# A change to a kernel

A Trainium2 kernel in Tile. Each change is traced through the code before it is run; then its result is given, and at the end why.

## The inputs

From the reference program:

~~~python
D_MODEL = 1024
BATCH = 1
SEQ = 512
DEPTH = 2
N_MIXERS = 2
DN_HEADS = 8
DN_HEAD_DIM = 128
DN_INNER = DN_HEADS * DN_HEAD_DIM
DN_CONV = 4
DN_CHUNK = 64
DN_IN_COLS = 4 * DN_INNER + 2 * DN_HEADS
CV_WIDTH = 31
MEM_LEN = 256
XA_HEADS = 4
XA_HEAD_DIM = D_MODEL // XA_HEADS
D_FF = 4 * D_MODEL
N_DN_LAYERS = (DEPTH + 1) // 2
N_CV_LAYERS = DEPTH // 2
RMS_EPS = 1e-6
LN_EPS = 1e-5
kernel_name = "hybrid_deltanet_conformer_xattn_trunk"
_drawn_inputs = setup_inputs
def setup_inputs(seed: int = 0) -> dict:
    key = jax.random.key(seed)
    ks = jax.random.split(key, 32)
    f32 = jnp.float32
    def nrm(k, shape, scale):
        return jax.random.normal(k, shape, f32) * scale
    def gain(k, shape):
        return 1.0 + 0.02 * jax.random.normal(k, shape, f32)
    dt = jax.random.uniform(ks[6], (N_DN_LAYERS, DN_HEADS), f32, 1e-3, 1e-1)
    return {
        "x": jax.random.normal(ks[0], (BATCH, SEQ, D_MODEL), f32),
        "mem": jax.random.normal(ks[1], (BATCH, MEM_LEN, D_MODEL), f32),
        "dn_norm": gain(ks[2], (N_DN_LAYERS, D_MODEL)),
        "dn_w_in": nrm(ks[3], (N_DN_LAYERS, D_MODEL, DN_IN_COLS), D_MODEL ** -0.5),
        "dn_w_conv": nrm(ks[4], (N_DN_LAYERS, DN_CONV, 3 * DN_INNER), DN_CONV ** -0.5),
        "dn_a_log": jnp.log(jax.random.uniform(ks[5], (N_DN_LAYERS, DN_HEADS), f32, 1.0, 16.0)),
        "dn_dt_bias": dt + jnp.log(-jnp.expm1(-dt)),
        "dn_out_norm": gain(ks[7], (N_DN_LAYERS, DN_HEAD_DIM)),
        "dn_w_out": nrm(ks[8], (N_DN_LAYERS, DN_INNER, D_MODEL), DN_INNER ** -0.5),
        "cv_norm": gain(ks[9], (N_CV_LAYERS, D_MODEL)),
        "cv_w_pw1": nrm(ks[10], (N_CV_LAYERS, D_MODEL, 2 * D_MODEL), D_MODEL ** -0.5),
        "cv_b_pw1": nrm(ks[11], (N_CV_LAYERS, 2 * D_MODEL), 0.02),
        "cv_w_dw": nrm(ks[12], (N_CV_LAYERS, CV_WIDTH, D_MODEL), CV_WIDTH ** -0.5),
        "cv_b_dw": nrm(ks[13], (N_CV_LAYERS, D_MODEL), 0.02),
        "cv_ln_g": gain(ks[14], (N_CV_LAYERS, D_MODEL)),
        "cv_ln_b": nrm(ks[15], (N_CV_LAYERS, D_MODEL), 0.02),
        "cv_w_pw2": nrm(ks[16], (N_CV_LAYERS, D_MODEL, D_MODEL), D_MODEL ** -0.5),
        "cv_b_pw2": nrm(ks[17], (N_CV_LAYERS, D_MODEL), 0.02),
        "xa_norm": gain(ks[18], (DEPTH, D_MODEL)),
        "xa_mem_norm": gain(ks[19], (DEPTH, D_MODEL)),
        "xa_w_q": nrm(ks[20], (DEPTH, D_MODEL, D_MODEL), D_MODEL ** -0.5),
        "xa_w_kv": nrm(ks[21], (DEPTH, D_MODEL, 2 * D_MODEL), D_MODEL ** -0.5),
        "xa_w_o": nrm(ks[22], (DEPTH, D_MODEL, D_MODEL), D_MODEL ** -0.5),
        "mlp_norm": gain(ks[23], (DEPTH, D_MODEL)),
        "mlp_w_up": nrm(ks[24], (DEPTH, D_MODEL, D_FF), D_MODEL ** -0.5),
        "mlp_w_down": nrm(ks[25], (DEPTH, D_FF, D_MODEL), D_FF ** -0.5),
        "final_norm": gain(ks[26], (D_MODEL,)),
    }
def setup_inputs(seed=0):
    import zlib
    import numpy as np
    out = dict(_drawn_inputs(seed))
    spreads = {}
    factors = {'dn_norm': 2.832,
     'dn_out_norm': 4.828,
     'cv_norm': 7.231,
     'cv_b_pw1': 7.209,
     'cv_b_dw': 3.95,
     'cv_ln_g': 6.89,
     'cv_ln_b': 7.95,
     'cv_b_pw2': 4.931,
     'xa_norm': 8.0,
     'xa_mem_norm': 8.0,
     'final_norm': 2.812}
    for name, (base, spread) in spreads.items():
        noise = np.random.default_rng([zlib.crc32(name.encode()), seed]).standard_normal(out[name].shape)
        drawn = base * np.exp(spread * noise) if base else spread * noise
        out[name] = __import__('jax').numpy.asarray(drawn.astype(out[name].dtype))
    for name, factor in factors.items():
        out[name] = (out[name] * factor).astype(out[name].dtype)
    return out
~~~

## The kernel

This version passes the check below. Parts that the changes do not touch are left out, as marked.

~~~python
from contextlib import ExitStack
import concourse.bass as bass
import concourse.tile as tile
from concourse import mybir
from concourse.masks import make_identity
from concourse._compat import with_exitstack
F32 = mybir.dt.float32
F32R = mybir.dt.float32r
AF = mybir.ActivationFunctionType
ALU = mybir.AluOpType
AX = mybir.AxisListType
P = 128
NT = 512
NTAP = 5
KT = 8
EPS = 1e-6
LN_EPS = 1e-5
_VECS = ["dn_norm", "cv_norm", "xa_norm0", "xa_norm1", "xa_mem0", "xa_mem1", "mlp_norm0", "mlp_norm1",
         "ln_g", "ln_b", "b_pw2", "b_dw"]
OFF = {n: 8 * i for i, n in enumerate(_VECS)}
_o = 8 * len(_VECS)
OFF["b_pw1"] = _o
# ... lines 23 to 29 left out
NPRM = _o
NVEC = 8 * len(_VECS)
@with_exitstack
def tile_trunk(ctx, tc, xT, memT, prm_d, adt_d, bdw_d, tap_d, fin_d, w_ab, w_kq, w_v, w_z, w_dno, w_pw1, w_pw2,
               w_q, w_k, w_vv, w_o, w_up, w_dn, yT):
    nc = tc.nc
    pe, act, dve, pool = nc.tensor, nc.scalar, nc.vector, nc.gpsimd
    cp = ctx.enter_context(tc.tile_pool(name="cp", bufs=1))
    wp = ctx.enter_context(tc.tile_pool(name="wp", bufs=2))
    fsp = ctx.enter_context(tc.tile_pool(name="fsp", bufs=3))
    up = ctx.enter_context(tc.tile_pool(name="up", bufs=NSLOT))
    sp = ctx.enter_context(tc.tile_pool(name="sp", bufs=13))
    psp = ctx.enter_context(tc.tile_pool(name="psp", bufs=8, space=bass.MemoryType.PSUM))
    cnt = [0]
    def nm(s):
        cnt[0] += 1
        return f"{s}_{cnt[0]}"
    def slot(dt=F32, s="u", shape=(P, NT)):
        return up.tile(list(shape), dt, tag="u", name=nm(s))
    def psum(s="ps"):
        return psp.tile([P, NT], F32, tag="ps", name=nm(s))
    def small(n, s="sm"):
        return sp.tile([P, n], F32, tag="sm", name=nm(s))
    def const(shape, s, dt=F32):
        return cp.tile(list(shape), dt, tag=s, name=s)
    def tt(e, o, a, b, op):
        return e.tensor_tensor(out=o, in0=a, in1=b, op=op)
    def stt(o, a, s, b, op0, op1):
        return dve.scalar_tensor_tensor(out=o, in0=a, scalar=s, in1=b, op0=op0, op1=op1)
    def ts(e, o, a, s1, op0, s2=None, op1=None):
        if op1 is None:
            e.tensor_scalar(out=o, in0=a, scalar1=s1, scalar2=None, op0=op0)
        else:
            e.tensor_scalar(out=o, in0=a, scalar1=s1, scalar2=s2, op0=op0, op1=op1)
    def c4(t):
        return t.rearrange("p (c i) -> p c i", c=4)
    def over_i(t4, n=P):
        return t4.unsqueeze(2).to_broadcast([P, t4.shape[1], n])
    def over_c(t, n=4):
        return t.unsqueeze(1).to_broadcast([P, n, t.shape[1]])
    prm = const([P, NPRM], "prm")
    def pc(name, i=0):
        return prm[:, OFF[name] + i:OFF[name] + i + 1]
    def load_x(then=None):
        r = []
        for t in range(KT):
            h = slot(s="x")
            nc.sync.dma_start(out=h, in_=xT[t * P:(t + 1) * P, :])
            r.append(h)
            if then and t in then:
                then[t]()
        return r
    nc.sync.dma_start(out=prm[:, 0:NVEC], in_=prm_d[:, 0:NVEC])
    raw0 = wp.tile([P, 1024], F32, tag="raw", name="raw0", bufs=NRAW)
    def piece(e, i):
        e.dma_start(out=raw0[:, i * 256:(i + 1) * 256], in_=w_kq[0][:, i * 256:(i + 1) * 256])
    piece(act, 0)
    wab = slot(s="wab")[:, 0:P]
    xin = load_x({0: lambda: nc.sync.dma_start(out=wab, in_=w_ab), 2: lambda: piece(nc.sync, 2), 4: lambda: piece(nc.sync, 3)})
    adt = const([P, 16], "adt")
    ident = const([P, P], "ident")
    make_identity(nc, ident)
    ones = const([P, P], "ones")
    pool.memset(ones, 1.0)
    warm = psum("warm")
    for i in range(WARM):
        pe.matmul(warm[:, 0:P], ones, ones, start=True, stop=True)
    tri_le = const([P, P], "tri_le")
    pool.affine_select(out=tri_le, in_=ones, pattern=[[1, P]], compare_op=ALU.is_ge, fill=0.0,
                       base=0, channel_multiplier=-1)
    tri_gt = const([P, P], "tri_gt")
    pool.affine_select(out=tri_gt, in_=ones, pattern=[[-1, P]], compare_op=ALU.is_gt, fill=0.0,
                       base=0, channel_multiplier=1)
    ident_r = const([P, P], "ident_r", F32R)
    act.copy(ident_r, ident)
    piece(act, 1)
    later = const([P, P], "later", F32R)
    ts(pool, later, tri_le, 1.0, ALU.subtract, 1e30, ALU.mult)
    tri_mid = const([P, P], "tri_mid")
    ts(pool, tri_mid, tri_le, tri_le[:, 63:64], ALU.subtract)
    ind = const([P, 4], "ind")
    headm = const([P, 8], "headm")
    eps_rms = const([P, 1], "eps_rms")
    pool.memset(eps_rms, EPS)
    eps_ln = const([P, 1], "eps_ln")
    pool.memset(eps_ln, LN_EPS)
    order, srcs = [], {}
    def plan(key, src, n=2):
        srcs[key] = src
        for hf in range(n):
            order.append((key, hf))
    def plan_kv(layer, lo=0, hi=8):
        for i in range(lo, hi):
            if i < 4:
                plan(("K", layer, i), w_k[layer, i])
            else:
                plan(("V", layer, i - 4), w_vv[layer, i - 4])
    def plan_x(layer):
        for h in range(4):
            plan(("xq", layer, h), w_q[layer, h])
        for h in range(4):
            plan(("xo", layer, h), w_o[layer, h])
    def plan_mlp(layer, last=False):
        for kind, g in MLP_ORDER:
            if last and (kind, g) == ("dn", 3):
                break
            for i in range(4):
                plan((kind, layer, g * 4 + i), (w_up if kind == "up" else w_dn)[layer, g * 4 + i])
    for kind, gq in DN_ORDER:
        for i in range(2):
            j = gq * 2 + i
# ... lines 141 to 157 left out
    plan_x(1)
    plan_mlp(1, True)
    ws = {"next": 0, "split": 0, "load": 1, "raw": {0: raw0}, "hl": {}}
    def wload():
        u = ws["load"]
        key, hf = order[u]
        ws["load"] += 1
        raw = wp.tile([P, 1024], F32, tag="raw", name=nm("raw"), bufs=NRAW)
        nc.sync.dma_start(out=raw, in_=srcs[key][:, hf * 1024:(hf + 1) * 1024])
        ws["raw"][u] = raw
    def wsplit():
# ... lines 169 to 173 left out
        h = wp.tile([P, 1024], F32R, tag="wh", name=nm("wh"), bufs=NW)
        lo = wp.tile([P, 1024], F32R, tag="wl", name=nm("wl"), bufs=NW)
        ins = [act.copy(h, raw)]
        if u < 4:
            tc.keep_in_program_order(ins[0])
        (kind, i, *j), hf = order[u]
        gp = kind == "pw1" and 2 * i + hf > 6 or j and kind == "K" and i == 1 and hf == 0
        ins.append(tt(pool if gp else dve, lo, raw, h.bitcast(F32), ALU.subtract))
        if not gp:
            ws["ins"] = ins[1]
# ... lines 184 to 186 left out
    def wnext(key, hf):
        i = ws["next"]
        assert order[i] == (key, hf), (order[i], key, hf)
        while ws["load"] < min(i + NRAW + 2, len(order)):
            wload()
        while ws["split"] < min(i + (NW if i > 1 else 1 + i), len(order)):
            wsplit()
        ws["next"] += 1
        return ws["hl"].pop(i)
    def mm3(ps, wk, xk, first, last):
        (wh, wl), (xh, xl) = wk, xk
        pe.matmul(ps, wh, xh, start=first, stop=False)
        pe.matmul(ps, wh, xl, start=False, stop=False)
        pe.matmul(ps, wl, xh, start=False, stop=last)
    def wk(w, k):
        c = slice(k * P, (k + 1) * P)
        return w[0][:, c], w[1][:, c]
    def proj(w, xs, ps, k0=0, k1=KT):
        for k in range(k0, k1):
            mm3(ps, wk(w, k), xs[k], k == 0, k == KT - 1)
    def halves(key, hf, xs, reg, name, cut=4):
        st = {}
        def first():
            st["w"] = wnext(key, hf)
            reg[name] = psum("h")
            proj(st["w"], xs, reg[name], 0, cut)
        return [first, lambda: proj(st["w"], xs, reg[name], cut, 8)]
    def proj_moving(w, hf, q, xs, pss, cs_=None):
        for c, ps in enumerate(pss):
            if cs_ is not None and c not in cs_:
                continue
            cs = slice(c * P, (c + 1) * P)
            for kk in range(2):
                k = q * 4 + hf * 2 + kk
                xh, xl = xs[k]
                s = slice(kk * 512, (kk + 1) * 512)
                pe.matmul(ps, xh[:, cs], w[0][:, s], start=k == 0, stop=False)
                pe.matmul(ps, xh[:, cs], w[1][:, s], start=False, stop=False)
                pe.matmul(ps, xl[:, cs], w[0][:, s], start=False, stop=k == KT - 1)
    def split(src, s):
        h = slot(F32R, s + "h")
        act.copy(h, src)
        lo = slot(F32R, s + "l")
        tt(dve, lo, src, h.bitcast(F32), ALU.subtract)
        return h, lo
    urgent = []
    def run(mains, sides):
        last = max(int(k[0]) for k in sides) + 1
        for i in range(max(len(mains), last)):
            low = ws.get("ins")
            if i < len(mains):
                mains[i]()
            with ExitStack() as stack:
                if low is not None and i > FENCE:
                    stack.enter_context(tc.issue_after(low.ins))
                for k in sorted(k for k in sides if k[0] == i):
                    for f in sides[k]:
                        urgent.clear()
                        f()
                        if urgent and i > FENCE:
                            stack.enter_context(tc.issue_after(urgent[-1].ins))
    class Sides(dict):
        def at(self, i, rank, f, *a):
            self.setdefault((i, rank), []).append(lambda: f(*a))
    def diag2(v, n):
        vh = sp.tile([P, n], F32R, tag="sm", name=nm("vh"))
        dve.tensor_copy(vh, v)
        vl = small(n, "vl")
        tt(dve, vl, v, vh.bitcast(F32), ALU.subtract)
        r = []
        for x in (vh.bitcast(F32), vl):
            d = slot(F32R, "dg")[:, 0:n * P]
            tt(dve, d.rearrange("p (c i) -> p c i", c=n), over_c(ident, n), over_i(x), ALU.mult)
            r.append(d)
        return r
    def spread2(ps, dg):
        for i in range(2):
            pe.matmul(ps, later, dg[i], start=i == 0, stop=i == 1)
    def root_table():
        tc.keep_in_program_order(act.activation(small(1), eps_ln, AF.Sqrt))
    class Norm:
        def __init__(self, gname, eng=None, two=True):
            self.eng, self.two = eng or pool, two
            self.g, self.acc, self.xs, self.n = gname, None, [], 0
        def add(self, t, h):
            self.parts(t, h)
            self.square(h)
        def parts(self, t, h, pin=lambda i: i):
            xh = slot(F32R, "xh")
            pin(act.activation(xh, h, AF.Copy, scale=pc(self.g, t)))
            xl = slot(F32R, "xl")
            pin(stt(xl, h, pc(self.g, t), xh.bitcast(F32), ALU.mult, ALU.subtract))
            self.xs.append((xh, xl))
        def square(self, h):
            sq = slot(s="sq")
            ins = act.activation(sq, h, AF.Square)
            self.n += 1
            if self.acc is None:
                self.acc = sq
            else:
                tt(dve if self.n == KT else self.eng, self.acc, self.acc, sq, ALU.add)
            return ins
        def stat(self):
            ps = psum("ssq")
            for c in range(4):
                cs = slice(c * P, (c + 1) * P)
                ins = pe.matmul(ps[:, c:c + 1], self.acc[:, cs], ones[:, 0:1], start=True, stop=True)
                if not self.two:
                    tc.keep_in_program_order(ins)
            sd = small(4, "sd")
            act.activation(sd, ps[:, 0:4], AF.Sqrt, bias=eps_rms, scale=1.0 / 1024)
            self.tok = small(4, "rstd")
            dve.reciprocal(self.tok, sd)
            if self.two:
                self.dg = diag2(self.tok, 4)
                return
            self.dg = slot(s="dg")
            tt(dve, c4(self.dg), over_c(ident), over_i(self.tok), ALU.mult)
        def spread(self):
            ps2 = psum("rb")
            if self.two:
                spread2(ps2, self.dg)
            else:
                pe.matmul(ps2, ones, self.dg, start=True, stop=True)
            self.rb = slot(s="rb")
            act.copy(self.rb, ps2)
    def keepc(n, s):
        return cp.tile([P, n], F32, tag=s, name=s)
    def hcv(t, gq, c):
        return t.rearrange("p (h c) -> p h c", c=4)[:, 4 * gq:4 * gq + 4, c]
    class DeltaNet:
        def __init__(self, norm):
            self.n, self.xs = norm, norm.xs
            for n, s in ((64, "abt"), (32, "beta"), (32, "g"), (96, "egd"), (32, "sek"), (32, "nk"),
                         (32, "s_all"), (32, "sdec"), (32, "s_neg"), (32, "sdec_neg"), (32, "ssq"), (4, "tok")):
                setattr(self, s, keepc(n, s))
            self.V = cp.tile([P, P], F32R, tag="gsum", name="gsum")
            self.L = {}
            for s in ("DtM", "KT", "Kt", "Ai", "QT", "BT", "U", "VT", "VB", "Z", "OG", "ps", "M"):
                setattr(self, s, {})
            self.DB, self.fs = {}, {}
            self.S = [None, None]
        def gates(self):
# ... lines 330 to 334 left out
            for c in range(4):
                pe.transpose(ps_t[:, c * 32:(c + 1) * 32], ab[0:32, c * P:(c + 1) * P], ident[0:32, 0:32])
            abt, beta, g = self.abt, self.beta, self.g
            abp = ps_t[:, 0:128].rearrange("p (c x) -> p x c", c=4)
# ... lines 339 to 341 left out
            def hc3(t):
                return t.rearrange("p (h c) -> p h c", c=4)
# ... lines 344 to 347 left out
            y = small(32)
            act.activation(y, nx, AF.Exp)
            e1 = small(32)
            act.activation(e1, abt[:, 0:32], AF.Exp, scale=-1.0)
            ea = small(8)
            act.activation(ea, adt[:, 0:8], AF.Exp)
            den = small(32)
            ts(dve, den, y, 2.0, ALU.add)
            rc = small(32)
            dve.reciprocal(rc, den)
# ... lines 358 to 361 left out
            p = small(32)
            ts(dve, p, s2, 1.0 / 15, ALU.mult)
            for n in (13, 11, 9, 7, 5, 3):
                stt(p, p, 1.0 / n, s2, ALU.add, ALU.mult)
            lg = small(32)
            stt(lg, p, 1.0, s_, ALU.add, ALU.mult)
            mx = small(32)
            ts(dve, mx, xx, 0.0, ALU.max)
            spl = small(32)
            stt(spl, lg, -2.0, mx, ALU.mult, ALU.subtract)
            tt(dve, hc3(g), hc3(spl), over_i(ea, 4), ALU.mult)
            self.grep = slot(s="grep")[:, 0:P]
            dve.tensor_copy(self.grep.rearrange("p (a x) -> p a x", a=4), over_c(g))
            e2 = small(32)
            ts(dve, e2, e1, 1.0, ALU.add)
            dve.reciprocal(beta, e2)
        def decay_const(self, gq):
            if gq == 0:
                tc.keep_in_program_order(dve.tensor_reduce(out=ind, in_=ident.rearrange("p (x c) -> p c x", c=4),
                                                           op=ALU.add, axis=AX.X))
                hx = small(32)
                dve.tensor_reduce(out=hx, in_=ident.rearrange("p (x c) -> p x c", c=4), op=ALU.add, axis=AX.X)
                dve.tensor_reduce(out=headm, in_=hx.rearrange("p (a h) -> p h a", h=8), op=ALU.add, axis=AX.X)
                self.R = slot(F32R, "R")
                pool.tensor_copy(c4(self.R)[64:128], over_i(ind)[64:128])
            self.L[gq] = slot(F32R, "L")
            pool.tensor_copy(c4(self.L[gq])[0:64], over_i(headm[:, 4 * gq:4 * gq + 4])[0:64])
        def decay_sums(self):
            ps = psum("ct")
            pe.matmul(ps[:, 0:P], self.grep, tri_mid, start=True, stop=True)
            v = self.V
            act.copy(v, ps[:, 0:P])
            for a in (1, 3):
                rs = slice(32 * a, 32 * a + 32)
                tt(dve, v[rs], ps[rs, 0:P], v[rs].bitcast(F32), ALU.subtract)
            urgent.append(tt(dve, c4(self.R)[0:64], over_c(v.bitcast(F32))[0:64], over_i(ind)[0:64], ALU.mult))
        def decay_in(self, gq):
            urgent.append(stt(c4(self.L[gq])[64:128], over_c(self.V.bitcast(F32))[64:128], -1.0,
                over_i(headm[:, 4 * gq:4 * gq + 4])[64:128], ALU.mult, ALU.mult))
        def decay(self, hs):
            if 0 in hs:
                ps_g = psum("gsum")
                pe.matmul(ps_g[:, 0:32], ones, self.g, start=True, stop=True)
                pe.matmul(ps_g[:, 32:64], tri_gt, self.g, start=True, stop=True)
                pe.matmul(ps_g[:, 64:96], tri_le, self.g, start=True, stop=True)
                act.activation(self.egd, ps_g[:, 0:96], AF.Exp)
            for h in hs:
                ps = psum("dt")
                pe.matmul(c4(ps), ident_r, over_c(later), start=True, stop=False)
                pe.matmul(ps, self.L[h // 4][:, h % 4 * P:h % 4 * P + P], self.R, start=False, stop=True)
                dt = slot(s="dt")
                act.activation(dt, ps, AF.Exp)
                self.DtM[h] = dt
        def conv_raw(self, ps):
            raw = wp.tile([P, 542], F32, tag="cv", name=nm("cv"), bufs=NCV)
            pool.memset(raw[:, 0:3], 0.0)
            tt(dve, raw[:, 3:515], ps, self.n.rb, ALU.mult)
            return raw
        def conv_taps(self, raw, ti, npool):
            w = [pc("w_conv", ti * 4 + j) for j in range(4)]
            a = slot(s="cva")
            act.activation(a, raw[:, 0:512], AF.Copy, scale=w[0])
            for j in range(1, 4):
                if j <= npool:
                    b = slot(s="cvq")
                    act.activation(b, raw[:, j:j + 512], AF.Copy, scale=w[j])
                    tt(pool, a, a, b, ALU.add)
                else:
                    stt(a, raw[:, j:j + 512], w[j], a, ALU.mult, ALU.add)
            return a
        def silu(self, d, key):
            act.activation(d[key], d[key], AF.Silu)
        def ev_k(self, h):
            self.KT[h] = self.conv_taps(self.conv_raw(self.ps.pop(("k", h))), 8 + h, CONV_K)
        def ev_q(self, h):
            self.M["q", h] = self.conv_taps(self.conv_raw(self.ps.pop(("q", h))), h, CONV_Q)
        def k2(self, h):
            hc = slice(h * 4, h * 4 + 4)
            gq = h // 4
            kT = self.KT[h]
            ps = psum("kt")
            for c in range(4):
                pe.transpose(ps[:, c * P:(c + 1) * P], kT[:, c * P:(c + 1) * P], ident)
            psg = psum("G")
            for c in range(4):
                cs = slice(c * P, (c + 1) * P)
                pe.matmul(psg[:, cs], kT[:, cs], kT[:, cs], start=True, stop=True)
            sqk = slot(s="sqk")
            act.activation(sqk, ps, AF.Square)
            kt = slot(s="kt")
            act.copy(kt, ps)
            self.Kt[h] = kt
            bt0 = self.BT[h] = slot(s="bt")
            tt(dve, bt0, psg, self.DtM[h], ALU.mult)
            ssk = small(4)
            dve.tensor_reduce(out=ssk, in_=c4(sqk), op=ALU.add, axis=AX.X)
            ts(dve, self.sek[:, hc], ssk, EPS, ALU.add)
            rk = small(4)
            dve.reciprocal(rk, self.sek[:, hc])
            tt(dve, self.s_all[:, hc], rk, self.beta[:, hc], ALU.mult)
            tt(pool, c4(bt0), c4(bt0), over_i(self.s_all[:, hc]), ALU.mult)
        def q2(self, h):
            hc = slice(h * 4, h * 4 + 4)
            kT, qT = self.KT[h], self.M.pop(("q", h))
            ps = psum("ai")
            for c in range(4):
                cs = slice(c * P, (c + 1) * P)
                pe.matmul(ps[:, cs], kT[:, cs], qT[:, cs], start=True, stop=True)
            sqq = slot(s="sqq")
            act.activation(sqq, qT, AF.Square)
# ... lines 472 to 476 left out
        def q3(self, h):
            hc = slice(h * 4, h * 4 + 4)
            sqq = self.M.pop(("sqq", h))
            ps = psum("ssq")
            for c in range(4):
                pe.matmul(ps[:, c:c + 1], sqq[:, c * P:(c + 1) * P], ones[:, 0:1], start=True, stop=True)
            ts(dve, self.ssq[:, hc], ps[:, 0:4], EPS, ALU.add, EPS * P, ALU.mult)
        def fs_in(self, h):
            gq, bt, n = h // 4, c4(self.BT[h]), h % 4 * 4
            if gq not in self.DB:
                self.DB[gq] = fsp.tile([P, 1024], F32, tag="fs", name=nm("DB"))
                pool.memset(self.DB[gq], 0.0)
            db = self.DB[gq].rearrange("p (i n) -> p i n", n=32)
            for b in range(4):
                bs = slice(32 * b, 32 * b + 32)
                (dve.tensor_copy if gq else act.copy)(db[bs, :, n:n + 4], bt[bs, :, bs].rearrange("p c i -> p i c"))
        def fs_begin(self, gq):
            X = fsp.tile([P, 1024], F32, tag="fs", name=nm("X"))
            pool.memset(X, 0.0)
            pool.memset(X[:, 0:1024:33], 1.0)
            FT = fsp.tile([P, 1024], F32, tag="fs", name=nm("FT"))
            dve.transpose(out=FT, in_=self.DB.pop(gq))
            self.fs[gq] = FT, X
        def fs_steps(self, gq, j0, j1):
            B3, X3 = [t.rearrange("p (i j) -> p i j", j=32) for t in self.fs[gq]]
            for j in range(j0, min(j1, 31)):
                n, w = 31 - j, j + 1
                tmp = slot(s="fst")
                t3 = tmp[:, 0:n * w].rearrange("p (i j) -> p i j", j=w)
                tt(dve, t3, B3[:, w:32, j:w].to_broadcast([P, n, w]),
                   X3[:, j:w, 0:w].to_broadcast([P, n, w]), ALU.mult)
                tt(dve, X3[:, w:32, 0:w], X3[:, w:32, 0:w], t3, ALU.subtract)
        def fs_end(self, gq):
            t = fsp.tile([P, 1024], F32, tag="fs", name=nm("UB"))
            dve.transpose(out=t, in_=self.fs[gq][-1])
            self.fs[gq] = t.rearrange("p (i n) -> p n i", n=32)
        def mg_pre(self, h):
            u0, bt = slot(s="u0"), self.BT.pop(h)
            pool.memset(u0, 0.0)
            for b in range(4):
                bs = slice(32 * b, 32 * b + 32)
                pool.memset(c4(bt)[bs, :, bs], 0.0)
            self.M[h] = u0, bt
        def mg_a(self, h):
            (u0, bt), n = self.M[h], slice(h % 4 * 4, h % 4 * 4 + 4)
            for b in range(4):
                bs = slice(32 * b, 32 * b + 32)
                (act.copy if b % 2 else dve.tensor_copy)(c4(u0)[bs, :, bs], self.fs[h // 4][bs, n, :])
            x0 = slot(s="x0")
            dve.transpose(out=x0, in_=u0)
            self.M[h] = u0, x0, bt
        def mg_w(self, h):
            u0, x0, bt = self.M[h]
            ps = psum("mg")
            for c in range(4):
                pe.matmul(c4(ps)[:, c, 0:96], bt[:, c * P:(c + 1) * P], c4(x0)[:, c, 0:96], start=True, stop=True)
            w = slot(s="w")
            act.activation(c4(w)[:, :, 0:96], c4(ps)[:, :, 0:96], AF.Copy, scale=-1.0)
            self.M[h] = u0, u0, w, 1
        def mg_y(self, h):
# ... lines 537 to 541 left out
            for c in range(4):
                pe.matmul(c4(ps)[0:r, c, cs], c4(w)[k, c, 0:r], c4(y)[k, c, cs], start=True, stop=True)
            if n < 3:
                y = slot(s="y")
                act.copy(c4(y)[0:r, :, 32 * n + 32:128], c4(ps)[0:r, :, 32 * n + 32:128])
            tt(dve, c4(u0)[0:r, :, cs], c4(u0)[0:r, :, cs], c4(ps)[0:r, :, cs], ALU.add)
            self.M[h] = u0, y, w, n + 1
        def mg_end(self, h):
            self.mg_y(h)
            self.U[h] = self.M.pop(h)[0]
        def ev_v(self, h):
            self.M["v", h] = self.conv_raw(self.ps.pop(("v", h)))
        def tap_v(self, h):
            self.VT[h] = self.conv_taps(self.M.pop(("v", h)), 16 + h, CONV_V[h])
        def norm_k(self, gq):
            hs = slice(16 * gq, 16 * gq + 16)
            act.activation(self.nk[:, hs], self.sek[:, hs], AF.Sqrt)
            tt(dve, self.sdec[:, hs], self.s_all[:, hs], self.egd[:, 32 + 16 * gq:48 + 16 * gq], ALU.mult)
            for a, b in ((self.s_neg, self.s_all), (self.sdec_neg, self.sdec)):
                act.activation(a[:, hs], b[:, hs], AF.Copy, scale=-1.0)
        def v2(self, gq, c):
            ps = psum("vt")
            for i in range(4):
                pe.transpose(ps[:, i * P:(i + 1) * P], self.VT[4 * gq + i][:, c * P:(c + 1) * P], ident)
            vb = slot(s="vb")
            tt(dve, c4(vb), c4(ps), over_i(hcv(self.nk, gq, c)), ALU.mult)
            self.VB[gq, c] = vb
        def mm_z(self, gq, u, half):
            q, hf = u // 2, u % 2
            if u == 0 and half == 0:
                self.ps["z"] = [psum("z") for _ in range(4)]
            if half == 0:
                self.M["wz"] = wnext(("z", gq * 2 + q), hf)
            proj_moving(self.M["wz"], hf, q, self.xs, self.ps["z"], (0, 1) if half == 0 else (2, 3))
        def ev_z(self, gq):
            for c in range(4):
                z = slot(s="z")
                act.activation(z, self.ps["z"][c], AF.Silu, scale=self.tok[:, c:c + 1])
                self.Z[gq, c] = z
        def rec(self, gq, c, step):
# ... lines 582 to 584 left out
            M = self.M
            def egt(h):
                return self.egd[:, 64 + 4 * h + c:65 + 4 * h + c]
            if step == 0:
                r = self.VB[gq, c]
                if c > 0:
                    ps = psum("kS")
                    for i, h, isl in hs:
                        pe.matmul(ps[:, isl], self.KT[h][:, cs], self.S[gq][:, isl], start=True, stop=True)
                    r = slot(s="r")
                    for i, h, isl in hs:
                        urgent.append(stt(r[:, isl], ps[:, isl], egt(h), self.VB[gq, c][:, isl], ALU.mult, ALU.subtract))
                    if c < 3:
                        Se = slot(s="Se")
                        for i, h, isl in hs:
                            act.activation(Se[:, isl], self.S[gq][:, isl], AF.Copy, scale=egl[:, 4 * h + c:4 * h + c + 1])
                        M["Se"] = Se
                M["r"] = r
            elif step == 1:
                ps = psum("vn")
                for i, h, isl in hs:
                    pe.matmul(ps[:, isl], self.U[h][:, cs], M["r"][:, isl], start=True, stop=True)
                if c < 3:
                    M["vnd"] = vnd = slot(s="vnd")
                    urgent.append(tt(dve, c4(vnd), c4(ps), over_i(hcv(self.sdec_neg if c else self.sdec, gq, c)), ALU.mult))
                M["vn"] = vn = slot(s="vn")
                for i, h, isl in hs:
                    act.activation(vn[:, isl], ps[:, isl], AF.Copy,
                                   scale=(self.s_neg if c else self.s_all)[:, 4 * h + c:4 * h + c + 1])
            else:
                S0 = self.S[gq]
                if c < 3:
                    ps = psum("S")
                    for i, h, isl in hs:
                        pe.matmul(ps[:, isl], self.Kt[h][:, cs], M["vnd"][:, isl], start=True, stop=True)
                    S1 = slot(s="S")
                    if c == 0:
                        act.copy(S1, ps)
                    else:
                        urgent.append(tt(dve, S1, M["Se"], ps, ALU.add))
                    self.S[gq] = S1
                o = None
                if c > 0:
                    ps = psum("qS")
                    for i, h, isl in hs:
                        pe.matmul(ps[:, isl], self.QT[h][:, cs], S0[:, isl], start=True, stop=True)
                    o = slot(s="oq")
                    for i, h, isl in hs:
                        act.activation(o[:, isl], ps[:, isl], AF.Copy, scale=egt(h))
                pso = psum("o")
                for i, h, isl in hs:
                    pe.matmul(pso[:, isl], self.Ai[h][:, cs], M["vn"][:, isl], start=True, stop=True)
                M["o", gq, c] = pso, o
        def o_gate(self, gq, c):
# ... lines 639 to 651 left out
        def o_norm(self, gq):
            me = small(16)
            stt(me.rearrange("p (c h) -> p c h", h=4), self.M.pop(("ms", gq)).rearrange("p (c h) -> p c h", h=4), 1.0 / P,
                self.ssq[:, 16 * gq:16 * gq + 16].rearrange("p (h c) -> p c h", c=4), ALU.mult, ALU.add)
            sd = small(16)
            tc.keep_in_program_order(act.activation(sd, me, AF.Sqrt))
            rc = small(16)
            dve.reciprocal(rc, sd)
            for c in range(4):
                og = c4(self.OG[gq, c])
                tt(dve if c == 3 else pool, og, og, over_i(rc[:, 4 * c:4 * c + 4]), ALU.mult)
        def head_out(self, h):
            ps = psum("ogT")
            for c in range(4):
                cs = slice(c * P, (c + 1) * P)
                pe.transpose(ps[:, cs], self.OG[h // 4, c][:, (h % 4) * P:(h % 4 + 1) * P], ident)
            oh = slot(F32R, "oh")
            act.activation(oh, ps, AF.Copy, scale=pc("out_norm"))
            ol = slot(F32R, "ol")
            stt(ol, ps, pc("out_norm"), oh.bitcast(F32), ALU.mult, ALU.subtract)
            return oh, ol
    mem = {}
    def mem_load():
        mem["m"] = []
        for j in range(4):
            m = slot(s="mem")
            nc.sync.dma_start(out=m, in_=memT[j])
            mem["m"].append(m)
    def mem_square(j):
        sq = slot(s="msq")
        act.activation(sq, mem["m"][j], AF.Square)
        if j == 0:
            mem["acc"] = sq
        else:
            tt(pool, mem["acc"], mem["acc"], sq, ALU.add)
    def mem_stat():
        ps = psum("mssq")
        for mt in range(2):
            for i in range(2):
                o = i * 256 + mt * P
                pe.matmul(ps[:, mt:mt + 1], mem["acc"][:, o:o + P], ones[:, 0:1], start=i == 0, stop=i == 1)
        sd = small(2, "msd")
        act.activation(sd, ps[:, 0:2], AF.Sqrt, bias=eps_rms, scale=1.0 / 1024)
        mem["tok"] = keepc(2, "mtok")
        dve.reciprocal(mem["tok"], sd)
        for k in ("m", "acc"):
            del mem[k]
    def mem_diag():
        act.copy(later, ones)
        mem["dg"] = diag2(mem["tok"], 2)
    def mem_spread():
        ps = psum("mrs")
        spread2(ps[:, 0:256], mem.pop("dg"))
        mem["rs"] = slot(s="mrs")
        act.copy(mem["rs"][:, 0:256], ps[:, 0:256])
    def mem_gain(layer, half):
        gn = f"xa_mem{layer}"
        if half == 0:
            mem["xs"] = []
        for j in (2 * half, 2 * half + 1):
            if layer == 1:
                m = mem["m"][j].rearrange("p (k t) -> p k t", k=2)
                tt(dve, m, m, over_c(mem["rs"][:, 0:256], 2), ALU.mult)
            mh = slot(F32R, "mh")
            ml = slot(F32R, "ml")
            for i in range(2):
                ks = slice(i * 256, (i + 1) * 256)
                src = mem["m"][j][:, ks]
                g = pc(gn, 2 * j + i)
                act.activation(mh[:, ks], src, AF.Copy, scale=g)
                stt(ml[:, ks], src, g, mh[:, ks].bitcast(F32), ALU.mult, ALU.subtract)
                mem["xs"].append((mh[:, ks], ml[:, ks]))
    KV = {}
    def kv_unit(layer, u):
        if u == 0:
            KV[layer] = ([], {})
        K, V = KV[layer]
        if u < 8:
            if u % 2 == 0:
                mem["ps"] = psum("K")
            hf = u % 2
            proj(wnext(("K", layer, u // 2), hf), mem["xs"], mem["ps"][:, hf * 256:(hf + 1) * 256])
            if hf == 1 and layer == 1:
                kh, kl = slot(F32R, "Kh"), slot(F32R, "Kl")
                act.copy(kh, mem["ps"])
                tt(dve, kl, mem["ps"], kh.bitcast(F32), ALU.subtract)
                K.append((kh, kl))
            elif hf == 1:
                kf = slot(s="kf")
                mem["kf"] = tt(dve, kf.rearrange("p (k t) -> p k t", k=2), mem["ps"].rearrange("p (k t) -> p k t", k=2),
                               over_c(mem["rs"][:, 0:256], 2), ALU.mult)
                K.append(split(kf, "K"))
        else:
# ... lines 745 to 753 left out
    def v_ev(layer, g):
        V = KV[layer][1]
        for mt in range(2):
            r, ps = mem["tok"][:, mt:mt + 1], mem["ps"][mt]
            vh, vl = slot(F32R, "Vh"), slot(F32R, "Vl")
            if layer == 1:
                act.copy(vh, ps)
                tt(dve, vl, ps, vh.bitcast(F32), ALU.subtract)
            else:
                act.activation(vh, ps, AF.Copy, scale=r)
                stt(vl, ps, r, vh.bitcast(F32), ALU.mult, ALU.subtract)
            V[mt, g] = vh, vl
    def xattn(layer, norm, hres, nxt):
        K, V = KV[layer]
        xs = norm.xs
        st = {}
        def q_mm(m):
            st["ps", m] = psum("q")
            proj(wnext(("xq", layer, m // 2), m % 2), xs, st["ps", m])
        def q_ev(m):
            qf = slot(s="qf")
            stt(qf, st.pop(("ps", m)), 1.0 / 16, norm.rb, ALU.mult, ALU.mult)
            st["q", m] = split(qf, "q")
        def sc(h):
            pr = []
            kh, kl = K[h]
            for tp in range(2):
                ps = psum("sc")
                mxn = small(2)
                for i in range(2):
# ... lines 784 to 786 left out
                    for d in range(2):
                        ks = slice(d * 256, (d + 1) * 256)
                        qh, ql = st["q", 2 * h + d]
                        pe.matmul(o, qh[:, t_], kh[:, ks], start=d == 0, stop=False)
                        pe.matmul(o, qh[:, t_], kl[:, ks], start=False, stop=False)
                        pe.matmul(o, ql[:, t_], kh[:, ks], start=False, stop=d == 1)
                dve.tensor_reduce(out=mxn, in_=ps.rearrange("p (t m) -> p t m", t=2), op=ALU.max,
                                  axis=AX.X, negate=True)
                pe_ = slot(s="pexp")
                sm = small(2)
                for i in range(2):
                    act.activation(pe_[:, i * 256:(i + 1) * 256], ps[:, i * 256:(i + 1) * 256], AF.Exp,
                                   bias=mxn[:, i:i + 1], accum_out=sm[:, i:i + 1])
                rs = small(2)
                dve.reciprocal(rs, sm)
                p3 = pe_.rearrange("p (t m) -> p t m", t=2)
                tt(pool, p3, p3, over_i(rs, 256), ALU.mult)
                pr.append(pe_)
            st["p", h] = pr
        def tr(h):
            pts = []
            for mt in range(2):
                ps = psum("pT")
                for t in range(4):
                    pe.transpose(ps[:, t * P:(t + 1) * P],
                                 st["p", h][t // 2][:, (t % 2) * 256 + mt * P:(t % 2) * 256 + (mt + 1) * P],
                                 ident)
                pts.append(split(ps, "pT"))
            st["pt", h] = pts
        outs = [None] * 8
        def pv(h):
            for d in range(2):
                ps = psum("pv")
                for mt in range(2):
                    vh, vl = V[mt, h // 2]
                    vs = slice((h % 2) * 256 + d * P, (h % 2) * 256 + (d + 1) * P)
                    mm3(ps, (vh[:, vs], vl[:, vs]), st["pt", h][mt], mt == 0, mt == 1)
                outs[2 * h + d] = split(ps, "ao")
        new = []
        def o_ev(m, ps):
            hn = slot(s="h")
            tt(dve, hn, ps, hres[m], ALU.add)
            new.append(hn)
            nxt.add(m, hn)
        def ow(m):
            return wnext(("xo", layer, m // 2), m % 2), psum("xo")
# ... lines 833 to 869 left out
        def up_ev(g, i, ps):
            t = slot(s="rl")
            stt(t, ps, 0.0, norm.rb, ALU.max, ALU.mult)
            u = slot(s="u2")
            act.activation(u, t, AF.Square)
            hid.setdefault(g, []).append(split(u, "u"))
# ... lines 876 to 907 left out
    def phased(t):
        return t.rearrange("p (t s) -> p s t", s=4)
    def by_phase(t):
        return t.rearrange("p (s t) -> p s t", s=4)
    TAPS = {}
    def taps(m):
        TAPS[m] = []
        for i in range(9):
            t = slot(s="tap")
            nc.sync.dma_start(out=t, in_=tap_d[m - NTAP, i])
            TAPS[m].append(t)
    def conformer(norm, hres, nxt):
# ... lines 920 to 922 left out
        Y = [[slot(s="cy") for _ in range(2)] for _ in range(4)]
        for y in Y:
            nc.sync.dma_start(out=y[1], in_=bdw_d[512:1024].partition_broadcast(P))
        def pw_mm(m, hf):
            st[m, hf] = psum("pw")
            proj(wnext(("pw1", m), hf), xs, st[m, hf])
        def pw_ev(m):
# ... lines 930 to 934 left out
            if m == 0:
                x4 = c4(wp.tile([P, 544], F32, tag="cv", name=nm("xp"), bufs=NCV))
# ... lines 937 to 940 left out
            if m < NTAP:
                x7 = fsp.tile([P, 1024], F32, tag="fs", name=nm("x7"))[:, 0:1008].rearrange("p (q t) -> p q t", q=7)
# ... lines 943 to 947 left out
            x = wp.tile([P, 544], F32, tag="cv", name=nm("xg"), bufs=NCV)
# ... lines 949 to 959 left out
        def behind(ins, f, *a):
            if ins is None:
                return f(*a)
            with tc.issue_after(ins.ins):
                return f(*a)
        def pool_conv(m, x4):
            a = acc[m] = slot(s="ca")
            def tap(d):
                w, u, e = pc("w_tap", m * 31 + 30 - d), d // 4, d % 4
                if d == 0:
                    act.activation(c4(a), x4[:, :, 8:136], AF.Identity, scale=w, bias=pc("b_dw", m))
                    return
                b = slot(s="cvp")
                act.activation(c4(b)[:, e:4], x4[:, 0:4 - e, 8 - u:136 - u], AF.Copy, scale=w)
                if e:
                    act.activation(c4(b)[:, 0:e], x4[:, 4 - e:4, 7 - u:135 - u], AF.Copy, scale=w)
                tt(pool, a, a, b, ALU.add)
            return [lambda d=d: tap(d) for d in range(31)]
        def dve_conv(m, x7):
            def tap(d):
                w, u, e = pc("w_tap", m * 31 + 30 - d), d // 4, d % 4
                src = x7[:, 3 - e:7 - e, 8 - u:136 - u]
                if d == 0:
                    st["ca"] = psum("ca")
                    act.activation(c4(st["ca"]), src, AF.Identity, scale=w, bias=pc("b_dw", m))
                    return
                a = c4(st["ca"])
                first["tap"] = dve.scalar_tensor_tensor(out=a, in0=src, scalar=w, in1=a, op0=ALU.mult, op1=ALU.add)
                if d == 30:
                    acc[m] = slot(s="ca")
                    act.copy(acc[m], st.pop("ca"))
# ... lines 991 to 994 left out
            def tap_p(d):
                w, u, e = pc("w_tap", m * 31 + 30 - d), d // 4, d % 4
                y = b if d == n else slot(s="cvp")
                act.activation(c4(y), x7[:, 3 - e:7 - e, 8 - u:136 - u], AF.Copy, scale=w)
                if d > n:
                    tt(pool, b, b, y, ALU.add)
                st["share"] = d
            def join():
                assert st["share"] == 30
                first["tap"] = tt(dve, st["ca"], st["ca"], b, ALU.add)
                acc[m] = slot(s="ca")
                act.copy(acc[m], st.pop("ca"))
            todo_p.extend(lambda d=d: tap_p(d) for d in range(n, 31))
            return [lambda d=d: tap(d) for d in range(n)] + [join]
        def taps_pool(n):
            for _ in range(min(len(todo_p), n)):
                todo_p.pop(0)()
        def taps_dve(n):
            for _ in range(min(len(todo), n)):
                todo.pop(0)()
        turned = set()
        def moments(q):
            assert {2 * q, 2 * q + 1} <= turned
            for r in range(4):
                dve.bn_stats(out=bn[:, (r * 4 + q) * 6:(r * 4 + q) * 6 + 6],
                             in_=Y[r][q // 2][:, q % 2 * 256:q % 2 * 256 + 256])
        def turn(m):
            ps = psum("cvT")
            for r in range(4):
                pe.transpose(ps[:, r * P:(r + 1) * P], acc[m][:, r * P:(r + 1) * P], ident)
            del acc[m]
            for r in range(4):
                y = ps[:, r * P:(r + 1) * P]
                act.copy(Y[r][m // 4][:, m % 4 * P:m % 4 * P + P], y)
            turned.add(m)
# ... lines 1030 to 1077 left out
        after = {}
# ... lines 1079 to 1123 left out
    hl0 = wp.tile([P, 1024], F32R, tag="wh", name="wh0", bufs=NW), wp.tile([P, 1024], F32R, tag="wl", name="wl0", bufs=NW)
# ... lines 1125 to 1127 left out
    for i in range(4):
        s = slice(i * 256, (i + 1) * 256)
        pin(act.copy(hl0[0][:, s], raw0[:, s]))
        pin(tt(dve, hl0[1][:, s], raw0[:, s], hl0[0][:, s].bitcast(F32), ALU.subtract))
        for k in (2 * i, 2 * i + 1):
            n0.parts(k, xin[k], pin)
            if k == 0:
                wab3 = wab.rearrange("p (k x) -> p k x", k=KT)
                pin(act.copy(ab3[:, :, 0:16], wab3))
                pin(tt(dve, ab3[:, :, 16:32], wab3, ab3[:, :, 0:16].bitcast(F32), ALU.subtract))
    pin(n0.square(xin[0]))
    wsplit()
    D = DeltaNet(n0)
    mains, S = [], Sides()
    at = {}
    def main(kind, h):
        at[kind, h] = len(mains)
        mains.extend(halves((kind, h // 2), h % 2, n0.xs, D.ps, (kind, h), 3 if (kind, h) == ("k", 2) else 4))
    def mm_ab():
        w = wnext(("k", 0), 0)
        D.ps["ab"], D.ps["k", 0] = psum("ab"), psum("h")
        for k in range(KT):
            (xh, xl), (wh, wl), ps = n0.xs[k], wk(w, k), D.ps["k", 0]
            pe.matmul(ps, wh, xh, start=k == 0, stop=False)
            pe.matmul(ps, wl, xh, start=False, stop=False)
            pe.matmul(ps, wh, xl, start=False, stop=k == KT - 1)
            pe.matmul(D.ps["ab"][0:32, :], abp[:, 32 * k:32 * k + 32], xh, start=k == 0, stop=False)
            pe.matmul(D.ps["ab"][0:16, :], abp[:, 32 * k:32 * k + 16], xl, start=False, stop=k == KT - 1)
    mains.extend([mm_ab, lambda: None, lambda: None, lambda: None])
    at["k", 0] = 2
# ... lines 1158 to 1170 left out
    def squares(t0, t1):
        for t in range(t0, t1):
            n0.square(xin[t])
# ... lines 1174 to 1197 left out
    for h in range(8):
        S.at(K2[h], 2, D.k2, h)
        S.at(K2[h] + 2, 5, D.fs_in, h)
        S.at(Q2[h], 2, D.q2, h)
        S.at(Q2[h] + 1, 3, D.q3, h)
# ... lines 1203 to 1236 left out
    def do_mm(q, m):
        if m % 2 == 0:
            wdo[0] = wnext(("do", 2 * q + m // 4), m // 2 % 2)
        ps = psum("do")
        for k in range(4):
            mm3(ps, wk(wdo[0], m % 2 * 4 + k), os_[4 * q + k], k == 0, k == 3)
        return ps
    def do_first(m):
        ps = do_mm(0, m)
        tt(dve, xres[m], ps, xres[m], ALU.add)
# ... lines 1247 to 1256 left out
    def do_ev(m, ps):
        hn = slot(s="h")
        tt(dve, hn, ps, xres[m], ALU.add)
        h.append(hn)
        n1.add(m, hn)
# ... lines 1262 to 1273 left out
    LAST = ((0, 0), (1, 0), (0, 1), (1, 1), (2, 0), (2, 1), (3, 0), (3, 1))
    ws_ = []
    def load():
        for m in range(2):
            raw = wp.tile([P, 1024], F32, tag="raw", name=nm("raw"), bufs=NRAW)
            nc.sync.dma_start(out=raw, in_=w_dn[1, 12 + len(ws_) // 4][:, m * 1024:m * 1024 + 1024])
            ws_.extend([split(raw[:, q * 512:(q + 1) * 512], "wd") for q in range(2)])
    def finish(hid, cur):
        gt = fsp.tile([P, 1024], F32, tag="fs", name=nm("gt"))
        nc.sync.dma_start(out=gt, in_=fin_d.partition_broadcast(P))
        st = {}
        for c, g in LAST:
# ... lines 1286 to 1289 left out
            for j in range(4):
                pe.matmul(ps[:, j * P:(j + 1) * P], cur[4 * g + j][:, cs], ident, is_transpose=True, start=j == 0, stop=False)
            for k in range(KT):
                (xh, xl), (h, lo) = hid[k], ws_[8 * g + k]
                pe.matmul(ps, xh[:, cs], h, start=False, stop=False)
                pe.matmul(ps, xl[:, cs], h, start=False, stop=False)
                pe.matmul(ps, xh[:, cs], lo, start=False, stop=k == KT - 1)
            ss = small(1)
            act.activation(slot(s="fq"), ps, AF.Square, accum_out=ss)
            y = slot(s="y")
            if g == 0:
                b = small(1)
                ts(dve, b, ss, 1.0 / 1024, ALU.mult, EPS, ALU.add)
                tt(dve, y, ps, gt[:, gs], ALU.mult)
                st[c] = y, b
                continue
            y0, b = st.pop(c)
            sd, rc = small(1), small(1)
            act.activation(sd, ss, AF.Sqrt, bias=b, scale=1.0 / 1024)
            dve.reciprocal(rc, sd)
            act.activation(y0, y0, AF.Copy, scale=rc)
            stt(y, ps, rc, gt[:, gs], ALU.mult, ALU.mult)
            nc.sync.dma_start(out=yT[cs, 0:512], in_=y0)
            nc.sync.dma_start(out=yT[cs, 512:1024], in_=y)
    mlp(1, n5, h, None, None, finish, load)
NSLOT = 69
NCV = 6
NRAW = 3
PRE = ((2, 4), (2, 6))
DN_ORDER = (("k", 0), ("q", 0), ("z", 0), ("v", 0), ("k", 1), ("q", 1), ("z", 1), ("v", 1))
LAG = (0, 0, 1)
WARM = 9
SQ0 = 8
FENCE = 9
T_STAT = 5
T_DEC = 15
NW = 3
CONV_K, CONV_Q, CONV_V = 0, 1, (1, 1, 0, 0, 1, 1, 0, 0)
DEC1 = (39, 45)
K2 = (16, 15, 18, 19, 45, 46, 49, 48)
Q2 = (18, 20, 22, 23, 48, 50, 50, 53)
FS = ((22, 9), (52, 8))
MG = (36, 68)
V2 = (10, 9)
MGAIN = 12
ONORM = (74, 88)
HO = 77
REC = (44, 75)
MEM = 50
MSQ = 16
TAPV = (37, 38, 39, 40, 69, 69, 70, 71)
MLP_ORDER = [("up", 0), ("up", 1), ("dn", 0), ("up", 2), ("dn", 1), ("up", 3), ("dn", 2), ("dn", 3)]
TAPS_U = (6,) * 16 + (3, 2, 1, 2, 2, 2, 2, 2, 3) + (0,) * 7
TAPS_C = {5: 9, 6: 7, 7: 5}
SHARE = 8
CONV_SEQ = [("p", i) for i in range(16)] + [("k", i) for i in range(16)]
CONV_AFTER = [(3, ("t", 6)), (11, ("d", 1)), (14, ("c", 5, 0, 1, 2, 3)), (14, ("t", 7)), (16, ("c", 6, 0, 1, 2, 3)),
              (16, ("d", 2)), (18, ("c", 7, 0, 1, 2, 3)), (19, ("d", 0)), (23, ("d", 3)), (26, ("s", 0)), (27, ("d", 4)), (27, ("l", 0))]
CONV_AFTER += [(24, ("m", 3)), (25, ("m", 0)), (26, ("m", 1)), (27, ("m", 2))]
CONV_AFTER.sort(key=lambda a: (a[0], "ctdsml".find(a[1][0])))
CONV_AFTER += [(_i, ("o", _m)) for _m, _i in enumerate((29, 29, 30, 30, 30, 31, 31, 31))]
def _tiles_a(np, w):
    k, c = w.shape
    return w.reshape(k // 128, 128, c // 128, 128).transpose(2, 1, 0, 3)
def _pack_a(np, w, order=None):
    t = _tiles_a(np, w)
    if order is not None:
        t = t[order]
    m = t.shape[0]
    return np.ascontiguousarray(t.reshape(m // 2, 2, 128, 1024).transpose(0, 2, 1, 3).reshape(m // 2, 128, 2048))
def _pack_b(np, w):
    c = w.shape[1]
    t = w.reshape(2, 4, 128, c // 512, 512).transpose(3, 0, 2, 1, 4)
    return np.ascontiguousarray(t.reshape(c // 512 * 2, 128, 2048))
# ... lines 1364 to 1382 left out
    def vec(v):
        return v.reshape(-1, 128).T
# ... lines 1385 to 1416 left out
def kernel(**inputs):
# ... lines 1418 to 1420 left out
    arrays = _layout(np, inputs)
    nc = _bacc.Bacc("TRN2", target_bir_lowering=False, num_devices=1)
    args = [nc.dram_tensor(n, a.shape, mybir.dt.from_np(a.dtype), kind="ExternalInput").ap()
            for n, a in arrays.items()]
    args.append(nc.dram_tensor("yT", (512, 1024), F32, kind="ExternalOutput").ap())
# ... lines 1426 to 1431 left out
~~~

## The check

Each version is built for the chip and then run in the instruction-level simulator with its race detector on. The run must end, and the outputs must be finite and agree with the reference within bounds. A version can fail by a data race, a semaphore race, a deadlock, NaN or inf, wrong values, a read of memory that it has not written, or a refusal by the build. The simulator fills memory that was never written with NaN and refuses most reads of bytes that still belong to an earlier tile. Tile gives a tile its slot at its first write; tiles of one tag take their slots in the order in which the code first writes them, while other ready work may be reordered; a deadlock over slots is found when the kernel is built. The race detector takes semaphore waits and drains, with what follows from them, as order. Queue order serves between TensorE's matmuls and transposes, except in the row-tile case below; on another engine it does not order a compute instruction's write after an earlier compute instruction's read, whatever the distance. It also counts as data races, when nothing orders them, two engines on one PSUM bank and 32-partition quadrant, reads included; two matmuls from different row tiles of one tiling mode into one bank and quadrant; and two Pool instructions in which different Q7 cores both read or both write the same 16 partitions, the cores being counted from each operand's start partition. A wait on an engine's compute instruction covers its earlier compute instructions. Most reads of SBUF or PSUM bytes last written under another tensor's name are refused, padding included.

## Change 1, to the kernel above

~~~diff
--- before.py
+++ after.py
@@ -100,11 +100,9 @@
     tri_gt = const([P, P], "tri_gt")
     pool.affine_select(out=tri_gt, in_=ones, pattern=[[-1, P]], compare_op=ALU.is_gt, fill=0.0,
                        base=0, channel_multiplier=1)
-    ident_r = const([P, P], "ident_r", F32R)
-    act.copy(ident_r, ident)
     piece(act, 1)
-    later = const([P, P], "later", F32R)
-    ts(pool, later, tri_le, 1.0, ALU.subtract, 1e30, ALU.mult)
+    ones_r = const([P, P], "ones_r", F32R)
+    pool.tensor_copy(ones_r, ones)
     tri_mid = const([P, P], "tri_mid")
     ts(pool, tri_mid, tri_le, tri_le[:, 63:64], ALU.subtract)
     ind = const([P, 4], "ind")
@@ -261,7 +259,7 @@
         return r
     def spread2(ps, dg):
         for i in range(2):
-            pe.matmul(ps, later, dg[i], start=i == 0, stop=i == 1)
+            pe.matmul(ps, ones_r, dg[i], start=i == 0, stop=i == 1)
     def root_table():
         tc.keep_in_program_order(act.activation(small(1), eps_ln, AF.Sqrt))
     class Norm:
@@ -407,10 +405,11 @@
                 act.activation(self.egd, ps_g[:, 0:96], AF.Exp)
             for h in hs:
                 ps = psum("dt")
-                pe.matmul(c4(ps), ident_r, over_c(later), start=True, stop=False)
-                pe.matmul(ps, self.L[h // 4][:, h % 4 * P:h % 4 * P + P], self.R, start=False, stop=True)
+                pe.matmul(ps, self.L[h // 4][:, h % 4 * P:h % 4 * P + P], self.R, start=True, stop=True)
                 dt = slot(s="dt")
                 act.activation(dt, ps, AF.Exp)
+                pool.affine_select(out=c4(dt), in_=c4(dt), pattern=[[0, 4], [1, P]], compare_op=ALU.is_ge, fill=0.0,
+                                   base=0, channel_multiplier=-1)
                 self.DtM[h] = dt
         def conv_raw(self, ps):
             raw = wp.tile([P, 542], F32, tag="cv", name=nm("cv"), bufs=NCV)
@@ -697,7 +696,6 @@
         for k in ("m", "acc"):
             del mem[k]
     def mem_diag():
-        act.copy(later, ones)
         mem["dg"] = diag2(mem["tok"], 2)
     def mem_spread():
         ps = psum("mrs")
~~~

### Trace

1. Hunks, in order.
 - Constants: `ident_r` and `later` (both [128,128] F32R, pool `cp`) go, along with `act.copy(ident_r, ident)` and the Pool `ts` that built `later`. `ones_r` ([128,128] F32R, `cp`) is added, written by `pool.tensor_copy(ones_r, ones)`.
 - `spread2`: the stationary operand becomes `ones_r`.
 - `decay`: the mask matmul goes, the L/R matmul becomes `start=True, stop=True`, and an in-place `pool.affine_select` on `dt` (tag "u", [128,512]) follows the Exp.
 - `mem_diag`: `act.copy(later, ones)` goes.

2. `ones_r`. Its source is written by `pool.memset(ones, 1.0)`, which comes earlier in the code. The copy runs on Pool, SBUF to SBUF, F32 to F32R, and Pool wrote the F32R tile `later` in the old code too. Each Q7 core reads and writes its own 16 partitions in both instructions. Every byte is written under the name `ones_r` before `spread2` reads it. The const pool shrinks by 512 B per partition, since two [128,128] fp32 tiles are replaced by one. Space cannot be the problem.

3. `spread2`. Which values did it use before? In the old code `mem_diag` overwrote `later` with ones, and every later spread used those ones. The new operand is 1.0 throughout. `pe.matmul(ps, ones_r, dg[i], start=i == 0, stop=i == 1)` sums the diagonal over partitions, so the broadcast is the same. A `two` norm spread before `mem_diag` would formerly have multiplied by the -1e30 mask, and now it would be correct. No loss arises here. The WAR dependence between the decay matmuls and `act.copy(later, ones)` disappears with the tile, and no other printed code hangs on it.

4. Remaining names. The printed lines hold no other use of `later` or `ident_r`. Parts are left out (gates, rec, o_gate, mlp and others) and are not guessed at.

5. PSUM group in `decay`. Old: `ident_r` times `over_c(later)` with start, then L/R accumulating with `start=False`. New: one matmul, `start=True, stop=True`, [128,128] by [128,512], one bank. The Trainium skill's PSUM page says `first_mm` clears the written bits over the bank and overwrites, so nothing stale is added. The output spans all 512 columns and 128 partitions, so Exp reads only written data. No second group shares the tile.

6. Is the mask the same set of elements? `later` was `(tri_le - 1) * 1e30`, where `tri_le` keeps 1 for i - p >= 0. So `later[p,i]` is 0 for i >= p and -1e30 for i < p, repeated over four chunks. The new select uses `pattern=[[0, 4], [1, P]]`, base 0, multiplier -1, on `c4(dt)` of shape [128,4,128]. The value is 0*c + i - p, kept when >= 0.
 - p=0: every i is kept.
 - p=63: i=63..127 is kept.
 - p=127: only i=127 is kept.
 All four chunks behave alike, and the filled elements are 0.0, as exp(-1e30) was. After the select, `DtM` holds the same numbers.

7. Ordering of the select. ACT writes `dt`, Pool reads and writes it, and DVE reads it in `tt(dve, bt0, psg, self.DtM[h], ALU.mult)`. All are accesses of one tile, so the dependencies RAW and WAW are semaphored. In place, each Q7 core touches only its own 16 partitions. Pool reads SBUF, never PSUM, which is legal. No further slot is taken, because `dt` is the slot that existed before, so the slot cycle length is unchanged apart from one more Pool instruction in each dependency chain.

8. The value between Exp and the select. What does Exp see for i < p? R and L give V[i] - V[p] per head and chunk: R's first 64 rows are V times `ind`, and L's last 64 rows are -V times `headm`. V is the cumulative sum of g, centred by `tri_mid` at column 63. The centring cancels in the difference, leaving cum(i) - cum(p). `g` is `spl` times `ea`, and `spl` is `stt(spl, lg, -2.0, mx, ALU.mult, ALU.subtract)`, that is -softplus, so g <= 0. For i >= p the difference is <= 0 and safe. For i < p it is the positive sum of |g| over tokens i+1..p.

9. Size of that sum from the inputs. `dn_norm` is scaled by 2.832 and `dn_w_in` by D_MODEL^-0.5, so the pre-activation spreads by about 2.8. `dn_dt_bias` is about log(dt), near -3 for dt around 0.05. The mean softplus of N(-3, 2.8) is the relu part, 2.83*0.2275 - 3*0.1446 = 0.21, plus about 1.645*0.080 = 0.13, giving about 0.34. Over 127 tokens this is about 43. It is then multiplied by exp(a_log), uniform in 1 to 16, so at 8 the sum is about 345. The fp32 exponential overflows above about 88.7. A head needs a factor of only about 2.1 to pass that at the corner p=127, i=0, and nearly all of the eight heads exceed it. So `act.activation(dt, ps, AF.Exp)` writes +inf over much of the lower triangle.

10. What did the old code do at the same place? The mask matmul put -1e30 + 345 in those cells before Exp, giving exactly 0, so no inf was formed. The old finite constant 1e30, applied ahead of the exponential, guarded against exactly this.

11. Does inf reach an output? `affine_select` fills by predicate and does not multiply by a mask, so inf is replaced by 0.0 and inf*0 never occurs. `bt0` and the `Ai` products use the cleaned tile. The outputs would then be finite and right. The inf is nevertheless written to SBUF by ACT and read by Pool as an input, which is inf on the way, on every schedule. Whether the run stops at it depends on a finiteness check on instruction results, about which the printed code says nothing.

12. Weighing. Masks, space, PSUM bits, ordering and the new constant all close. The one certain deviation is the overflow at the Exp of `decay`, first met at h=0 or the first head whose factor passes about 2. It is neutralised in value by the select immediately after. The forecast leans to inf being reported at that activation, with a pass as the serious alternative if only the outputs are examined.

Verdict before the run: it produces NaN or inf (chance of passing: 42 in 100).

### Result

The version produced NaN or inf.

~~~text
NonfiniteError: dt.float32@dt_117_608_set:[[512, 128], [1, 512]]_acted has 25325 nonfinite elements, 38.64288330078125%
~~~

## Trying a fix

Steps 8 and 9 found it. `dt_117_608_set`, 128 partitions by 512 columns, is a `dt` of `decay`. Its 25325 nonfinite values are 38.64% of 65536, below the 32512 cells with i < p. The exponent must be bounded before `act.activation(dt, ps, AF.Exp)`.

~~~diff
--- before.py
+++ after.py
@@ -407,4 +407,5 @@
                 ps = psum("dt")
                 pe.matmul(ps, self.L[h // 4][:, h % 4 * P:h % 4 * P + P], self.R, start=True, stop=True)
+                ts(dve, ps, ps, 0.0, ALU.min)
                 dt = slot(s="dt")
                 act.activation(dt, ps, AF.Exp)
~~~

Kept cells have exponents at or below zero apart from rounding, so `ALU.min` with 0.0 leaves them alone, and every discarded cell becomes at most exp(0) = 1 before the select zeroes it. The fp32 write stays in the bank of `ps`, with no new tile. The new risk is eight more vector instructions, which can shift the schedule and its slot waits; tile dependencies order all three engines. A pass is likely. Chance of passing: 88 in 100.

The patched version passed the check.

The run confirms that bounding the exponent removes the nonfinite values and that the added vector instructions bring no deadlock or race; it was not made on a chip. The patch cures the fault and keeps the post-Exp mask. It gives up the direct step from matmul to Exp: each head now needs a vector pass over its PSUM bank first. The clamp could instead write `dt`, with Exp then in place.

## Why change 1 failed

The deciding rule, that an inf in an activation's result fails even where a later instruction discards it, comes from the message. Before the change, `pe.matmul(c4(ps), ident_r, over_c(later), start=True, stop=False)` protected these lines by putting −1e30 in the cells with i < p ahead of Exp. Whether a chip would be harmed is unclear: if the select fills by predicate, inf vanishes, but no run on a chip is shown.

The trace in hindsight. Steps 8 to 10 decided it, and they hold. The recount agrees: 0.34 × 127 is about 43, and 88.7 / 43 is about 2.1. The claim of inf "over much of the lower triangle" fits the count, about 78% of the cells below the diagonals.

Step 11 left open whether the run stops at this intermediate inf; the message settles that it does. Its claim that the select removes inf by predicate rests on a reading of `fill=0.0`: the patched version passed, but there the select meets no inf. Step 4 could not see whether left-out lines use the removed names; no such use stopped either version.

To carry over. When a mask moves from before an operation that can overflow, such as an exponential, to after it, the cells to be discarded are still computed. Work out from the input scales how large their operands can become, and bound them where the result could overflow.
